# A change to a kernel

A Trainium2 kernel in raw Bass. Each change is traced through the code before it is run; then its result is given, and at the end why.

## The inputs

From the reference program:

~~~python
D_MODEL = 1024
BATCH = 1
SEQ = 256
DEPTH = 1
HEAD_DIM = 64
Q_BLOCK = 128
N_BRANCH = 4
BRANCH_WIDTH = 256
MOBA_HEADS = 4
MOBA_BLOCK = 256
MOBA_TOPK = 3
DIFF_HEADS = 4
DIFF_QK_DIM = 32
DIFF_V_DIM = 2 * DIFF_QK_DIM
SB_HEADS = 4
SWA_Q_HEADS = 4
SWA_KV_HEADS = 2
SWA_WINDOW = 128
REL_BUCKETS = 32
REL_MAX_DIST = 128
N_BIAS_HEADS = MOBA_HEADS + DIFF_HEADS + SWA_Q_HEADS
N_GROUPS = 4
EXPERTS_PER_GROUP = 8
N_EXPERTS = N_GROUPS * EXPERTS_PER_GROUP
EXPERT_TOPK = 2
D_EXPERT = 512
MOE_BLOCK = 128
NORM_EPS = 1e-6
MOBA_COLS = 3 * MOBA_HEADS * HEAD_DIM
DIFF_COLS = DIFF_HEADS * (4 * DIFF_QK_DIM + DIFF_V_DIM)
SB_COLS = 3 * SB_HEADS * HEAD_DIM
SWA_COLS = (SWA_Q_HEADS + 2 * SWA_KV_HEADS) * HEAD_DIM
IN_COLS = MOBA_COLS + DIFF_COLS + SB_COLS + SWA_COLS
kernel_name = "hybrid_gated_moba_diff_stickbreak_swa_hmoe"
_drawn_inputs = setup_inputs
def setup_inputs(seed: int = 0) -> dict:
    key = jax.random.key(seed)
    ks = jax.random.split(key, 24)
    def nrm(k, shape, scale):
        return jax.random.normal(k, shape, jnp.float32) * scale
    return {
        "x": nrm(ks[0], (BATCH, SEQ, D_MODEL), 1.0),
        "rel_bias": nrm(ks[1], (REL_BUCKETS, N_BIAS_HEADS), 0.5),
        "g_mix": 1.0 + nrm(ks[2], (DEPTH, D_MODEL), 0.02),
        "w_in": nrm(ks[3], (DEPTH, D_MODEL, IN_COLS), D_MODEL ** -0.5),
        "diff_lq1": nrm(ks[4], (DEPTH, DIFF_QK_DIM), 0.1),
        "diff_lk1": nrm(ks[5], (DEPTH, DIFF_QK_DIM), 0.1),
        "diff_lq2": nrm(ks[6], (DEPTH, DIFF_QK_DIM), 0.1),
        "diff_lk2": nrm(ks[7], (DEPTH, DIFF_QK_DIM), 0.1),
        "diff_subln": 1.0 + nrm(ks[8], (DEPTH, DIFF_V_DIM), 0.02),
        "swa_sinks": nrm(ks[9], (DEPTH, SWA_Q_HEADS), 1.0),
        "w_gate": nrm(ks[10], (DEPTH, N_BRANCH, D_MODEL, D_MODEL), D_MODEL ** -0.5),
        "w_br": nrm(ks[11], (DEPTH, N_BRANCH, BRANCH_WIDTH, D_MODEL), BRANCH_WIDTH ** -0.5),
        "w_o": nrm(ks[12], (DEPTH, D_MODEL, D_MODEL), D_MODEL ** -0.5),
        "g_ffn": 1.0 + nrm(ks[13], (DEPTH, D_MODEL), 0.02),
        "w_route_group": nrm(ks[14], (DEPTH, D_MODEL, N_GROUPS), D_MODEL ** -0.5),
        "b_route_group": nrm(ks[15], (DEPTH, N_GROUPS), 0.01),
        "w_route_expert": nrm(ks[16], (DEPTH, D_MODEL, N_EXPERTS), D_MODEL ** -0.5),
        "b_route_expert": nrm(ks[17], (DEPTH, N_EXPERTS), 0.01),
        "w1": nrm(ks[18], (DEPTH, N_EXPERTS, D_MODEL, D_EXPERT), D_MODEL ** -0.5),
        "w3": nrm(ks[19], (DEPTH, N_EXPERTS, D_MODEL, D_EXPERT), D_MODEL ** -0.5),
        "w2": nrm(ks[20], (DEPTH, N_EXPERTS, D_EXPERT, D_MODEL), D_EXPERT ** -0.5),
        "g_final": 1.0 + nrm(ks[21], (D_MODEL,), 0.02),
    }
def setup_inputs(seed=0):
    import zlib
    import numpy as np
    out = dict(_drawn_inputs(seed))
    spreads = {}
    factors = {'diff_subln': 9.782,
     'swa_sinks': 45.652,
     'b_route_group': 64.0,
     'b_route_expert': 4.767,
     'g_final': 7.523,
     'g_ffn': 3.242}
    for name, (base, spread) in spreads.items():
        noise = np.random.default_rng([zlib.crc32(name.encode()), seed]).standard_normal(out[name].shape)
        drawn = base * np.exp(spread * noise) if base else spread * noise
        out[name] = jnp.asarray(drawn.astype(out[name].dtype))
    for name, factor in factors.items():
        out[name] = (out[name] * factor).astype(out[name].dtype)
    return out
~~~

## The kernel

This version passes the check below. Parts that the changes do not touch are left out, as marked.

~~~python
from contextlib import ExitStack
import concourse.bass as bass
from concourse import mybir
F32 = mybir.dt.float32
F32R = mybir.dt.float32r
BF16 = mybir.dt.bfloat16
I32 = mybir.dt.int32
ALU = mybir.AluOpType
ACT = mybir.ActivationFunctionType
AX = mybir.AxisListType.X
P = 128
TOK = 256
NT = TOK // P
D = 1024
KD = D // P
HD = 64
EPS = 1e-6
BANK = 512
NEG = 1.0e30
C_ID, C_SLOT, C_IOTA = 0, 128, 192
C_GE, C_ONE, C_DIAG, C_W = 232, 360, 488, 872
CAP = 64
NG, EPG = 4, 8
NE = NG * EPG
DE = 512
CE = DE // P
PAIRS = NE // 2
BLOCKS = TOK // CAP
UNIT = 4096
RING, RING1 = 10, 5
EXPERT_SLOTS = (0, 8, 9, 1, 2, 3, 5, 4, 6, 7)
PAIR_UNITS = 6
PEEL = 2
STEP = 5
LOOPS = 2
LAST_PIECES = ((1, 0, 0, 0, 4), (1, 0, 0, 4, 8), (1, 2, 0, 0, 4), (1, 2, 0, 4, 8), (1, 4, 2, 0, 2), (1, 4, 2, 2, 4),
# ... lines 37 to 39 left out
PIECED = 2
LAST_COLS = (slice(0, BANK), slice(BANK, BANK + TOK), slice(BANK + TOK, D))
MAP = 3 * P
TILE_COLS = [(0, P), (P, MAP)]
A_, B_, C_BR, D_ = range(4)
QK = dict(Aq=0, Ak=2, Bq1=4, Bq2=5, Bk1=6, Bk2=7, Cq=8, Ck=10, Dq=12, Dk=14)
V_AT = [0, 256, 512, 768]
LAM_INIT = 0.2
LAST_ORDER = (0, 2, 1, 3)
# ... lines 49 to 61 left out
def hybrid_decoder_layer(nc, a, out):
# ... lines 63 to 72 left out
    with ExitStack() as ctx:
        at = [16512]
        def place(name, shape, dt=F32, offset=None):
            size = 2 if dt == BF16 else 4
            for n in shape[1:]:
                size *= n
            if offset is None:
                offset = at[0]
                at[0] += (size + 31) // 32 * 32
            return nc.alloc_sbuf_tensor_at(name, list(shape), dt, offset=offset)
        sem = lambda name: ctx.enter_context(nc.semaphore(name))
        bank = [ctx.enter_context(nc.psum_tensor(f"bank{i}", [P, BANK], F32)) for i in range(8)]
# ... lines 85 to 149 left out
        bmask = place("bmask", [12, MAP], offset=shared + 7168 + 64 + 1536)
        dvec = place("dvec", [12, MAP], offset=shared + 7168 + 64 + 3072)
        at[0] = ring_at + 4 * UNIT
        qk = place("qk", [P, 15, TOK])
        bias = place("bias", [P, 12, TOK])
        prob0 = place("prob0", [P, 2, MAP])
        prob = (prob0, prob1)
        assert at[0] <= ring_at + 3 * 4 * UNIT
# ... lines 158 to 187 left out
        dram_vec = nc.dram_tensor("dram_vec", (12, MAP), F32, kind="Internal").ap()
# ... lines 189 to 191 left out
        slot_no = cst[:, C_SLOT:C_SLOT + CAP]
        names = """cst small wr late scratch biasT hk tr1 dvec lamx lame proj projA projD scores sread norm probs
            maps logs ptps dd pt gate tanh pv oev bsq brms ob oTps oTs br mrg first_half bf x1 x2 squared
            half0 half1 scaled rs h2T hkh hkl total mTps mTh mTl hTh hTl high low wo h2ps lg_ps eg sums e2 asg
# ... lines 196 to 200 left out
        def split_count(xi, k):
            return 4 + 2 * (xi - 1) + k // 4 + 1 if xi else k // 2 + 1
        def parts(xi, piece):
            u = where[split[xi]]
            size = 4 if xi else 2
            ks = slice(size * piece, size * piece + size)
            cols = slice(BANK - TOK, BANK) if split[xi] == ("in", 5, 0) else slice(0, BANK)
            w = units[u % RING1][:].rearrange("p (k n) -> p k n", k=KD)
            return w[:, ks, cols], high[xi % 2][:, ks, cols], low[u % RING1][:, ks, cols]
        def part_free(eng, xi):
            if xi >= 2:
                kind, i, n = split[xi - 2]
                if kind == "in":
                    eng.wait_ge(s["proj"], ends[i])
                else:
                    eng.wait_ge(s["gate"], 4 * i + 2 * n + 2)
        def high_part(act, xi, piece):
            if xi == 0 and piece < 2:
                act.wait_ge(s["first_half"], 16)
            else:
                arrived(act, where[split[xi]])
            if split[xi] == ("in", 4, 0):
                act.wait_ge(s["queries"], 16 * 4)
            part_free(act, xi)
            w, hi, lo = parts(xi, piece)
            nc.scalar.activation(hi, w, ACT.Copy).then_inc(s["high"], 1)
        def low_part(eng, ops, xi, piece):
            eng.wait_ge(s["high"], split_count(xi, (4 if xi else 2) * piece))
            w, hi, lo = parts(xi, piece)
            ops.tensor_tensor(lo, w, hi.bitcast(F32), ALU.subtract).then_inc(s["low"], 1)
        def branch_parts(b):
            u = where[("br", b, 0)]
            k = u % RING1
            return u, units[k][:, 0:2 * D].rearrange("p (c n) -> p c n", c=2), br_high[k][:], br_low[k][:]
        def moe_sems(tag):
            ns = "P Pw gat xT A B sg hid hTp STp hT ST gs Y yh y0 y1 comb".split()
            return {n: sem(f"s_{tag}_{n}") for n in ns}
# ... lines 238 to 240 left out
        def arrived(eng, unit):
            eng.wait_ge(s_unit[unit % RING1], 16 * (unit // RING1 + 1))
        def slot_of(n):
            return EXPERT_SLOTS[n % RING]
        def unit_value(n, i=0):
            k = slot_of(n)
            first = EXPERT_SLOTS.index(k)
            return i * (16 * PAIR_UNITS * STEP // RING) + 16 * (slot_uses[k] + (n - first) // RING + 1)
        def free_of(n, i=0):
            p, r = divmod(n, PAIR_UNITS)
            p = i * STEP + p
            return ((main["A"], p + 1), (main["B"], p + 1), (main["Y"], 2 * p + 2))[r // 2]
        def expert_source(r, expert):
            w = (a["w1"], a["w3"], a["w2"])[r // 2]
            e = expert + r % 2
            rows = CE if r >= 4 else KD
            return w[0, bass.ds(e, 1)].rearrange("e (p k) n -> p (e k) n", p=P, k=rows)
        def unit_view(k, r):
            return units[k][:].rearrange("p (k n) -> p k n", k=(CE if r >= 4 else KD))
        def banked(first, cols):
            n = cols.start // BANK
            return bank[first + n][:, cols.start - n * BANK:cols.stop - n * BANK]
        def last_bank(piece):
            return banked(6, LAST_COLS[piece]) if piece < 2 else bank[5][:, 0:TOK]
        def turned_part(b, c):
            return bank[c][:, 0:TOK] if b == D_ else bank[7][:, c * TOK:(c + 1) * TOK]
        def halves_turned(b, c):
            return b + 1 + (c if b == D_ else 0)
        def branch_bank(b, j):
            return bank[(6, 7, 2, 3)[j] if b == D_ else 6 + j % 2]
        block = ctx.enter_context(nc.Block())
        @block.sync
        def _(sp):
# ... lines 274 to 277 left out
            def router_loads():
                sp.dma_start(gffn[:], a["g_ffn"][0].rearrange("(p k) -> p k", k=KD)).then_inc(s["wr"], 16)
                sp.dma_start(wr[:, :, 0:NG], a["w_route_group"][0].rearrange("(p k) n -> p k n", k=KD)).then_inc(s["wr"], 16)
                sp.dma_start(wr[:, :, NG:], a["w_route_expert"][0].rearrange("(p k) n -> p k n", k=KD)).then_inc(s["wr"], 16)
                sp.dma_start(rbias[:, 0:NG], a["b_route_group"][0].partition_broadcast(P)).then_inc(s["wr"], 16)
                sp.dma_start(rbias[:, NG:], a["b_route_expert"][0].partition_broadcast(P)).then_inc(s["wr"], 16)
            def small_loads():
                sp.dma_start(relb[:], a["rel_bias"]).then_inc(s["small"], 16)
                sp.dma_start(onehot[:], a["bucket_onehot"]).then_inc(s["small"], 16)
                sp.dma_start(bmask[:], a["bias_mask"]).then_inc(s["small"], 16)
                for i, n in enumerate(("diff_lq1", "diff_lk1", "diff_lq2", "diff_lk2")):
                    sp.dma_start(lqk[:, i // 2, i % 2, :], a[n][0].partition_broadcast(P)).then_inc(s["small"], 16)
                sp.dma_start(sub[:], a["diff_subln"][0].partition_broadcast(P)).then_inc(s["small"], 16)
                sp.dma_start(sinks[:], a["swa_sinks"][0].partition_broadcast(P)).then_inc(s["small"], 16)
                sp.dma_start(cst[:, C_GE:], a["constants"][:, C_GE:]).then_inc(s["tri"], 16)
            def released(u):
                kind, i, n = stream[u]
                if kind == "in":
                    sp.wait_ge(s["proj"], ends[i])
                elif kind == "gate":
                    sp.wait_ge(s["gate"], 4 * i + 2 * n + 2)
                elif kind == "br":
                    sp.wait_ge(s["br"], 4 * i + 4)
                else:
                    sp.wait_ge(s["wo"], 2 + 2 * i)
            w_in = a["w_in"][0].rearrange("(p k) n -> p k n", k=KD)
            w_o = a["w_o"][0].rearrange("(p k) n -> p k n", k=KD)
            for u, (kind, i, n) in enumerate(stream):
# ... lines 306 to 308 left out
                if kind == "in":
# ... lines 310 to 312 left out
                    if i == 4:
                        for place_of, head in enumerate((0, 2, 1, 3)):
                            to = dst[:, :, TOK + place_of * HD:TOK + (place_of + 1) * HD]
                            head_cols = src[:, :, TOK + head * HD:TOK + (head + 1) * HD]
                            sp.dma_start(to, head_cols).then_inc(s["queries"], 16)
                        src, dst = src[:, :, 0:TOK], dst[:, :, 0:TOK]
# ... lines 319 to 335 left out
            def load_expert_unit(n, i=0, loop=False):
# ... lines 337 to 346 left out
                else:
                    sp.wait_ge(*free_of(n - RING, i))
                p, r = divmod(n, PAIR_UNITS)
                sp.dma_start(unit_view(slot_of(n), r), expert_source(r, (i * STEP + p) * 2)).then_inc(s_unit[slot_of(n)], 16)
            head = 2 * PAIR_UNITS
            for n in range(RING):
                load_expert_unit(n)
            for half in range(2):
                for n in (RING, RING + 1):
                    if half == 0:
                        sp.wait_ge(s["half_up"], 1)
                    else:
                        sp.wait_ge(*free_of(n - RING))
                    part = (slice(None), slice(2 * half, 2 * half + 2), slice(None))
                    r = n % PAIR_UNITS
                    dst, src = unit_view(slot_of(n), r)[part], expert_source(r, 2)[part]
                    sp.dma_start(dst, src).then_inc(s_unit[slot_of(n)] if half else s["early"], 16)
            assert head == RING + 2
            span = STEP * PAIR_UNITS
            with sp.Fori(0, LOOPS) as i:
                for n in range(head, head + span):
                    load_expert_unit(n, i, loop=True)
            count = PAIRS * PAIR_UNITS
            for n in range(head + LOOPS * span, count - PIECED * PAIR_UNITS):
                load_expert_unit(n)
            sp.wait_ge(s["pos"], 1)
            sp.dma_start(gfin[:], a["g_final"].partition_broadcast(P)).then_inc(s["late"], 16)
            for i, (before_last, r, n_half, k0, k1) in enumerate(LAST_PIECES):
                cols = slice(None) if n_half == 2 else slice(n_half * BANK, (n_half + 1) * BANK)
                n0 = count - (before_last + 1) * PAIR_UNITS + r
                for n in (n0, n0 + 1):
# ... lines 378 to 390 left out
            for t in range(NT):
                for n in range(2):
                    sp.wait_ge(*((s[("half0", "half1")[t]], 1) if n == 0 else (s["scaled"], t + 1)))
                    cols = slice(n * BANK, (n + 1) * BANK)
                    sp.dma_start(out[0, t * P:(t + 1) * P, cols], xg[:, t, cols]).then_inc(s["stored"], 16)
            sp.wait_ge(s["stored"], 16 * 2 * NT)
        @block.gpsimd
        def _(pool):
            pool.wait_ge(s["dvec"], 1)
            pool.dma_start(dram_vec, dvec[:]).then_inc(s["scratch"], 16)
            pool.wait_ge(s["scratch"], 16)
            pool.dma_start(bias[:], bass.AP(dram_vec.tensor, 0, [[1, P], [MAP, 12], [1, TOK]])).then_inc(s["biasT"], 16)
            for t in range(NT):
                for n in range(2):
# ... lines 405 to 412 left out
        def _(act):
            chain = [0]
            def link(ins):
                chain[0] += 1
                ins.then_inc(s["chain_a"], 1)
                act.wait_ge(s["chain_a"], chain[0])
            def root(n, src, scale, dst, done):
                act.wait_ge(s["sums"], n)
                nc.scalar.activation(dst, src, ACT.Sqrt, bias=eps, scale=scale).then_inc(done, 1)
# ... lines 422 to 428 left out
            def block_out(i):
                unit, col, kind, to, scale = blocks[i]
                src = bank[i % 8][:, 0:TOK]
                if kind in "TK":
                    return qk[:, to, :], src, scale
                if kind == "V":
                    return vv[:, to[1], V_AT[to[0]]:V_AT[to[0]] + 256], src, scale
                return vv[:, :, V_AT[3]:V_AT[3] + P], src.rearrange("p (t n) -> p t n", t=NT), scale
# ... lines 437 to 457 left out
            def exponentials(st):
                b, h = divmod(st, 4)
                par = st % 2
                pr = prob[par]
# ... lines 462 to 466 left out
                else:
                    act.wait_ge(s["sread"], st + 1)
                if b == C_BR:
                    link(nc.scalar.activation(pr[:, 1, :], pr[:, 0, :], ACT.Abs))
                    link(nc.scalar.activation(pr[:, 1, :], pr[:, 1, :], ACT.Exp, scale=-1.0))
                    return
                for mp in range(2 if b == B_ else 1):
                    for t, (c0, c1) in enumerate(TILE_COLS):
                        last = nc.scalar.activation(pr[:, mp, c0:c1], pr[:, mp, c0:c1], ACT.Exp, scale=-1.0,
                                                    bias=nm[:, par, mp, t:t + 1], accum_out=lsum[:, par, mp, t:t + 1])
                last.then_inc(s["maps"] if b == B_ else s["probs"], 1)
            def keys_on_rows(st):
                if st >= 1:
                    act.wait_ge(s["pv"], st)
                if st // 4 == C_BR:
                    act.wait_ge(s["dd"], st % 4 + 1)
                    nc.scalar.activation(pT[:], prob[st % 2][:, 0, :], ACT.Exp).then_inc(s["pt"], 1)
                else:
                    act.wait_ge(s["ptps"], st + 1)
                    nc.scalar.activation(pT[:], bank[2][:, 0:MAP], ACT.Copy).then_inc(s["pt"], 1)
            def turned_high(b, c=1):
                act.wait_ge(s["oTps"], halves_turned(b, c))
                if b >= 1:
                    act.wait_ge(s["br"], 4 * b)
                if b == D_:
                    nc.scalar.activation(oT_hi[:, c, :], turned_part(b, c), ACT.Copy).then_inc(s["oTh"], 1)
                else:
                    nc.scalar.activation(oT_hi[:].rearrange("p c t -> p (c t)"), bank[7][:], ACT.Copy).then_inc(s["oTh"], 1)
            exponentials(0)
            for st in range(16):
                b, h = divmod(st, 4)
                ahead = st + 1 if st < 15 else None
                keys_on_rows(st)
                if b == C_BR and h == 0:
                    turned_high(1)
                if ahead:
                    exponentials(ahead)
                if b in (B_, D_) and h == 0:
                    turned_high(b - 1)
                if ahead and ahead // 4 == C_BR:
                    l = prob[ahead % 2][:, 1, :]
                    nc.scalar.activation(l, l, ACT.Ln, bias=unit1).then_inc(s["logs"], 1)
# ... lines 509 to 516 left out
                if st == 15:
                    turned_high(D_, 0)
                n, t = divmod(h, 2)
                act.wait_ge(s["gate"], st + 1)
                if b >= 1:
# ... lines 522 to 532 left out
            for j in range(4):
                t, i = divmod(j, 2)
                act.wait_ge(s["mTps"], j + 1)
                nc.scalar.activation(hT_hi[:, 4 * i:4 * i + 4, t * P:(t + 1) * P],
                                     bank[j][:].rearrange("p (k t) -> p k t", k=4), ACT.Copy, scale=0.5).then_inc(s["mTh"], 1)
            link(nc.scalar.activation(warm, unit1, ACT.Sqrt))
            def second_part(t):
                act.wait_ge(s["hkl"], 2 * t + 1)
                nc.scalar.activation(hk_2[:, t, :, :], rest[:, t, :, :], ACT.Copy).then_inc(s["hkh"], 1)
# ... lines 542 to 573 left out
            def first_half_squared(done):
                for t in range(NT):
                    nc.scalar.activation(rest[:, t, 0:4, :], bank[2 * t][:].rearrange("p (k q) -> p k q", q=P), ACT.Square,
                                         accum_out=ss4[:, t, 0:1]).then_inc(done, 1)
# ... lines 578 to 614 left out
        def _(dve):
            chain = [0]
            def link(ins):
                chain[0] += 1
                ins.then_inc(s["chain_d"], 1)
                dve.wait_ge(s["chain_d"], chain[0])
            def squares(t, junk):
                nc.vector.tensor_tensor_reduce(out=junk, in0=x[:, t, :], in1=x[:, t, :], scale=1.0, scalar=0.0,
                                               op0=ALU.mult, op1=ALU.add, accum_out=ss[:, t:t + 1]).then_inc(s["sums"], 1)
            def normalise(t, n, done):
                dve.wait_ge(s["rms"], n)
                link(nc.vector.reciprocal(rs[:, t:t + 1], rs[:, t:t + 1]))
                nc.vector.tensor_scalar(hk[:, t, :, :], x[:, t, :].rearrange("p (q k) -> p k q", k=KD),
                                        rs[:, t:t + 1], None, ALU.mult).then_inc(done, 1)
# ... lines 629 to 645 left out
            dve.wait_ge(s["table"], 1)
            nc.vector.tensor_tensor(dvec[:], bank[7][0:12, 0:MAP], bmask[:], ALU.add).then_inc(s["dvec"], 1)
            dve.wait_ge(s["tri"], 16)
            nc.vector.tensor_scalar(before_bf[:], at_or_after, -1.0, 1.0, ALU.mult, ALU.add).then_inc(s["bf"], 1)
# ... lines 650 to 658 left out
            def block_out(i):
                unit, col, kind, to, scale = blocks[i]
                src = bank[i % 8][:, 0:TOK]
                if kind in "TK":
                    return qk[:, to, :], src, scale
                if kind == "V":
                    return vv[:, to[1], V_AT[to[0]]:V_AT[to[0]] + 256], src, scale
                return vv[:, :, V_AT[3]:V_AT[3] + P], src.rearrange("p (t n) -> p t n", t=NT), scale
# ... lines 667 to 675 left out
            def biased(par, mp, src, table):
                for t, (c0, c1) in enumerate(TILE_COLS):
                    keys = bias[:, table, 127::-1] if t == 0 else bias[:, table, 255::-1]
                    last = nc.vector.tensor_tensor_reduce(out=prob[par][:, mp, c0:c1], in0=src[:, c0:c1], in1=keys,
                                                          scale=1.0, scalar=4.0 * NEG, op0=ALU.add, op1=ALU.min,
                                                          accum_out=nm[:, par, mp, t:t + 1])
                return last
            def front(st):
                b, h = divmod(st, 4)
                par = st % 2
                dve.wait_ge(s["scores"], st + 1)
                if st >= 2:
                    dve.wait_ge(s["pt"], st - 1)
                if b == B_:
                    biased(par, 0, bank[0], 4 + h)
                    biased(par, 1, bank[1], 4 + h).then_inc(s["sread"], 1)
                elif b == C_BR:
                    nc.vector.tensor_tensor(prob[par][:, 0, :], bank[par][:, 0:MAP], cst[:, C_DIAG:C_DIAG + MAP],
                                            ALU.add).then_inc(s["sread"], 1)
                else:
                    biased(par, 0, bank[par], h if b == A_ else 8 + h).then_inc(s["sread"], 1)
                    if b == D_:
                        dve.wait_ge(s["sread"], st + 1)
                        nc.vector.tensor_scalar(nm[:, par, 0, :], nm[:, par, 0, :], nsink[:, h:h + 1], None,
                                                ALU.min).then_inc(s["norm"], 1)
            def difference(st):
# ... lines 702 to 705 left out
                link(nc.vector.tensor_scalar(lsum[:, par, 1, :], lsum[:, par, 1, :], neg_lam, None, ALU.mult))
                for t, (c0, c1) in enumerate(TILE_COLS):
                    link(nc.vector.tensor_scalar(pr[:, 1, c0:c1], pr[:, 1, c0:c1], lsum[:, par, 1, t:t + 1],
                                                 None, ALU.mult))
                for t, (c0, c1) in enumerate(TILE_COLS):
                    last = nc.vector.scalar_tensor_tensor(out=pr[:, 0, c0:c1], in0=pr[:, 0, c0:c1],
                                                          scalar=lsum[:, par, 0, t:t + 1], in1=pr[:, 1, c0:c1],
                                                          op0=ALU.mult, op1=ALU.add)
                last.then_inc(s["probs"], 1)
            def softplus(st):
                pr = prob[st % 2]
                dve.wait_ge(s["logs"], st % 4 + 1)
                nc.vector.scalar_tensor_tensor(out=pr[:, 1, :], in0=pr[:, 0, :], scalar=0.0, in1=pr[:, 1, :],
                                               op0=ALU.max, op1=ALU.add).then_inc(s["probs"], 1)
            def log_weights(st):
                pr = prob[st % 2]
                dve.wait_ge(s["ptps"], st + 1)
                nc.vector.tensor_tensor(pr[:, 0, :], pr[:, 0, :], bank[2][:, 0:MAP], ALU.subtract).then_inc(s["dd"], 1)
            def head_output(st):
                b, h = divmod(st, 4)
                par = st % 2
                if b in (A_, D_):
                    dve.wait_ge(s["probs"], st + 1)
                    if b == D_:
# ... lines 730 to 742 left out
            def head_squares_summed():
                dve.wait_ge(s["oev"], 8)
                sq = head_squares[:].rearrange("p c (g d) -> p (c g) d", d=HD)
                link(nc.vector.tensor_tensor(sq, heads, heads, ALU.mult))
                nc.vector.tensor_reduce(rms, sq, AX, ALU.add).then_inc(s["bsq"], 1)
            def head_norms_end():
                dve.wait_ge(s["brms"], 1)
                link(nc.vector.reciprocal(rms, rms))
                link(nc.vector.tensor_tensor(heads, heads, rms.unsqueeze(2).broadcast_to([P, 8, HD]), ALU.mult))
                nc.vector.tensor_tensor(heads, heads, sub[:].unsqueeze(1).broadcast_to([P, 8, HD]),
                                        ALU.mult).then_inc(s["ob"], 1)
            def turned(b, c=1):
                dve.wait_ge(s["oTh"], halves_turned(b, c))
                if b == D_:
                    nc.vector.tensor_tensor(oT_lo[:, c, :], turned_part(b, c), oT_hi[:, c, :].bitcast(F32),
                                            ALU.subtract).then_inc(s["oTs"], 1)
                else:
                    nc.vector.tensor_tensor(oT_lo[:].rearrange("p c t -> p (c t)"), bank[7][:],
                                            oT_hi[:].bitcast(F32).rearrange("p c t -> p (c t)"),
                                            ALU.subtract).then_inc(s["oTs"], 1)
            def merge(b, j):
                n, t = divmod(LAST_ORDER[j] if b == D_ else j, 2)
                cols = slice(n * BANK, (n + 1) * BANK)
                chunk = sig[:, t, cols]
                dve.wait_ge(s["br"], 4 * b + j + 1)
# ... lines 768 to 777 left out
            for st in range(16):
                b, h = divmod(st, 4)
                ahead = st + 1 if st < 15 else None
                if ahead:
                    front(ahead)
                if b == C_BR:
                    log_weights(st)
                if b >= 1 and h == 0:
# ... lines 786 to 795 left out
                if b >= 1 and st < 15:
                    merge(b - 1, h)
                if ahead and ahead // 4 == C_BR and ahead != 8:
                    softplus(ahead)
                if st == 7:
# ... lines 801 to 810 left out
            def merged_low(t):
                for i in range(2):
                    dve.wait_ge(s["mTh"], 2 * t + i + 1)
                    ks, rows = slice(4 * i, 4 * i + 4), slice(t * P, (t + 1) * P)
                    nc.vector.scalar_tensor_tensor(out=hT_lo[:, ks, rows], in0=bank[2 * t + i][:].rearrange("p (k t) -> p k t", k=4),
                                                   scalar=0.5, in1=hT_hi[:, ks, rows].bitcast(F32),
                                                   op0=ALU.mult, op1=ALU.subtract).then_inc(s["mTl"], 1)
            turned(D_, 1)
# ... lines 819 to 826 left out
            def add_product(t, n):
                dve.wait_ge(s["wo"], 2 * n + t + 1)
                cols = slice(n * BANK, (n + 1) * BANK)
                return nc.vector.tensor_tensor(x[:, t, cols], x[:, t, cols], bank[4 + 2 * t + n][:], ALU.add)
            for t in range(NT):
                link(add_product(t, 0))
            for t in range(NT):
                add_product(t, 1).then_inc(s["x1"], 1)
                for i in range(2):
# ... lines 836 to 838 left out
                    dve.wait_ge(s["h2ps"], 2 * t + i + 1)
                    ks = slice(4 * i, 4 * i + 4)
                    nc.vector.tensor_tensor(h2T[:, ks, t * P:(t + 1) * P], bank[2 * t + i][:].rearrange("p (k t) -> p k t", k=4),
                                            gffn[:, ks].unsqueeze(2).broadcast_to([P, 4, P]), ALU.mult).then_inc(s["h2T"], 1)
            V = nc.vector
# ... lines 844 to 846 left out
            R = NG + NE
# ... lines 848 to 885 left out
            def picks(z, p, pair, first=False):
                if not first:
                    dve.wait_ge(z["gat"], 2 * p)
                    dve.wait_ge(z["STp"], p)
                V.tensor_tensor(pick[:].rearrange("p t (g s) -> p t g s", g=2),
                                slot[:, :, bass.ds(2 * pair, 2)].unsqueeze(3).broadcast_to([P, NT, 2, CAP]),
                                slot_no.unsqueeze(1).unsqueeze(1).broadcast_to([P, NT, 2, CAP]),
                                ALU.is_equal).then_inc(z["P"], 1)
            def gates_of_pair(z, p, pair, first=False):
                if not first:
                    dve.wait_ge(z["STp"], p)
                V.tensor_copy(pair_gate[:], gate3[:, :, bass.ds(2 * pair, 2), :]).then_inc(z["Pw"], 1)
            def turned_picks(z, p, first=False, to=pickT):
                dve.wait_ge(z["STp"], p + 1)
                if not first:
                    dve.wait_ge(z["hid"], p)
                    if to is pickT:
                        dve.wait_ge(z["comb"], p)
                V.tensor_copy(to[:].rearrange("p t q -> p (t q)"), bank[6][:, 0:TOK]).then_inc(z["ST"], 1)
                V.tensor_tensor_reduce(out=gate_sum[:].rearrange("p t g c -> p (t g c)"), in0=bank[6][:, TOK:TOK + 12],
                                       in1=own_gate[:].rearrange("p t g c -> p (t g c)"), scale=1.0, scalar=0.0,
                                       op0=ALU.mult, op1=ALU.add, accum_out=slot_gate[:]).then_inc(z["gs"], 1)
            def gathered(z, p, first=False):
                for half in range(2):
                    dve.wait_ge(z["gat"], 2 * p + half + 1)
                    if not first:
                        dve.wait_ge(z["B"], p)
                    V.tensor_tensor(xT[:, 4 * half:4 * half + 4, :],
                                    bank[6 + half][:].rearrange("p (k q) -> p k q", k=4),
                                    gffn[:, 4 * half:4 * half + 4].unsqueeze(2).broadcast_to([P, 4, P]),
                                    ALU.mult).then_inc(z["xT"], 1)
            def hidden(z, p, first=False):
                dve.wait_ge(z["sg"], p + 1)
                dve.wait_ge(z["B"], p + 1)
                dve.wait_ge(z["gs"], p + 1)
                if not first:
                    dve.wait_ge(z["hTp"], p)
                V.scalar_tensor_tensor(out=hid[:], in0=sg[:], scalar=slot_gate[:], in1=bank[5][:],
                                       op0=ALU.mult, op1=ALU.mult).then_inc(z["hid"], 1)
            def outputs(z, p, first=False):
                if not first:
                    dve.wait_ge(z["comb"], p)
                for n in range(2):
                    dve.wait_ge(z["yh"], 2 * p + n + 1)
                    cols = slice(n * BANK, (n + 1) * BANK)
                    V.tensor_tensor(y_lo[:, cols], bank[6 + n][:], y_hi[:, cols].bitcast(F32),
                                    ALU.subtract).then_inc((z["y0"], z["y1"])[n], 1)
            def experts(p, first=False, last=False):
                gates_of_pair(main, p, p, first)
                turned_picks(main, p, first, last_pickT if last else pickT)
                if not last:
                    picks(main, p + 1, p + 1)
                hidden(main, p, first)
                if not last:
                    gathered(main, p + 1)
                    outputs(main, p, first)
# ... lines 942 to 969 left out
            def first_half_weighted(squared, done):
                for t in range(NT):
                    dve.wait_ge(squared, t + 1)
                    V.tensor_tensor(xg[:, t, 0:BANK], bank[2 * t][:], gfin[:, 0:BANK], ALU.mult).then_inc(done, 1)
# ... lines 974 to 1009 left out
        def _(pe):
            mm = nc.tensor.matmul
            pe.wait_ge(s["cst"], 32)
            for t in range(NT):
                pe.wait_ge(s["hk"], t + 1)
                for k in range(KD):
                    c = (k % 2) * TOK + t * P
                    last = nc.tensor.transpose(bank[4 + k // 2][:, c:c + P], hk[:, t, k, :], ident)
                    if t == NT - 1 and k % 2:
                        last.then_inc(s["tr1"], 1)
            def three(dst, a_hi, a_lo, b_hi, b_lo, first, last):
                mm(dst, a_hi, b_hi, start=first, stop=False)
                mm(dst, a_hi, b_lo, start=False, stop=False)
                return mm(dst, a_lo, b_hi, start=False, stop=last)
            def project(i, t, ks):
                u, col, kind, to, scale = blocks[i]
                hi, lo = high[u % 2], low[u % RING1]
                dst = bank[i % 8]
                for k in ks:
                    pe.wait_ge(s["hTl"], k // 2 + 1)
                    pe.wait_ge(s["low"], split_count(u, k))
                    go = (k == 0, k == KD - 1)
                    if kind == "T":
                        c = slice(col, col + P)
                        last = three(dst[:, 0:TOK], hi[:, k, c], lo[:, k, c], hT_hi[:, k, :], hT_lo[:, k, :], *go)
                    else:
                        rows = slice(t * P, (t + 1) * P)
                        to_cols = rows if kind == "W" else slice(0, TOK)
                        c = slice(col, col + (P if kind == "W" else TOK))
                        last = three(dst[:, to_cols], hT_hi[:, k, rows], hT_lo[:, k, rows], hi[:, k, c], lo[:, k, c], *go)
                return last
            for quarter in range(4):
                for i in range(ends[0]):
                    last = project(i, None, range(2 * quarter, 2 * quarter + 2))
                    if quarter == 3:
                        last.then_inc(s["proj"], 1)
            pe.wait_ge(s["small"], 16 * 9)
            mm(bank[7][0:12, 0:MAP], relb[:], onehot[:], start=True, stop=True).then_inc(s["table"], 1)
            for i in range(ends[0], len(blocks)):
                kind, to = blocks[i][2:4]
                if i == 7:
                    pe.wait_ge(s["dvec"], 1)
                if i >= 8:
                    pe.wait_ge((s["projA"], s["projD"])[i % 2], (i - 8) // 2 + 1)
                for t in range(NT) if kind == "W" else [to[1] if kind == "V" else None]:
                    last = project(i, t, range(KD))
                last.then_inc(s["proj"], 1)
            nb = len(blocks)
            for b in (0, 4):
                i = max(i for i in range(nb) if i % 8 == b)
                pe.wait_ge((s["projA"], s["projD"])[i % 2], i // 2 + 1)
            def qk_rows(b, h):
                half = slice((h % 2) * HD, (h % 2) * HD + HD)
                if b == A_:
                    return [(QK["Aq"] + h // 2, QK["Ak"] + h // 2, half)]
                if b == B_:
                    rows = slice(32 * h, 32 * h + 32)
                    return [(QK["Bq1"], QK["Bk1"], rows), (QK["Bq2"], QK["Bk2"], rows)]
                if b == C_BR:
                    return [(QK["Cq"] + h // 2, QK["Ck"] + h // 2, half)]
                return [(QK["Dq"] + h % 2, QK["Dk"], slice((h // 2) * HD, (h // 2) * HD + HD))]
            def scores(st):
                b, h = divmod(st, 4)
                if st >= 1:
                    pe.wait_ge(s["sread"], st)
                maps = qk_rows(b, h)
                for i, (qb, kb, r) in enumerate(maps):
                    dst = bank[i if b == B_ else st % 2]
                    if b == C_BR:
                        mm(dst[:, 0:TOK], qk[r, kb, 0:P], qk[r, qb, :], start=True, stop=True)
                        last = mm(dst[:, TOK:MAP], qk[r, kb, P:TOK], qk[r, qb, P:TOK], start=True, stop=True)
                    else:
                        mm(dst[:, 0:P], qk[r, qb, 0:P], qk[r, kb, 0:P], start=True, stop=True)
                        last = mm(dst[:, P:MAP], qk[r, qb, P:TOK], qk[r, kb, :], start=True, stop=True)
                last.then_inc(s["scores"], 1)
            def gate_half(st, half):
                b, h = divmod(st, 4)
                n, t = divmod(h, 2)
                xi = split.index(("gate", b, n))
                hi, lo = high[xi % 2], low[where[split[xi]] % RING1]
                pe.wait_ge(s["low"], split_count(xi, 4 * half))
                if half == 0 and st >= 2:
                    pe.wait_ge(s["tanh"], st - 1)
                rows = slice(t * P, (t + 1) * P)
                for k in range(4 * half, 4 * half + 4):
                    last = three(bank[4 + st % 2][:], hT_hi[:, k, rows], hT_lo[:, k, rows], hi[:, k, :], lo[:, k, :],
                                 k == 0, k == KD - 1)
                if half:
                    last.then_inc(s["gate"], 1)
            def middle(st):
                pe.wait_ge(s["probs"], st + 1)
                if st >= 1:
                    pe.wait_ge(s["pt"], st)
                if st // 4 == C_BR:
                    mm(bank[2][:, 0:MAP], at_or_after, prob[st % 2][:, 1, :], start=True, stop=False, skip_group_check=True)
                    last = mm(bank[2][:, P:TOK], ones, prob[st % 2][:, 1, TOK:MAP], start=False, stop=True,
                              skip_group_check=True)
                else:
                    for c in range(3):
                        last = nc.tensor.transpose(bank[2][:, c * P:(c + 1) * P], prob[st % 2][:, 0, c * P:(c + 1) * P],
                                                   ident)
                last.then_inc(s["ptps"], 1)
            def values(st):
                b, h = divmod(st, 4)
                pe.wait_ge(s["pt"], st + 1)
                if st >= 1:
                    pe.wait_ge(s["oev"], st)
                c = V_AT[b] + (h if b != D_ else h // 2) * HD
                mm(bank[3][:, 0:HD], pT[:, 0:P], vv[:, 0, c:c + HD], start=True, stop=True)
                mm(bank[3][:, HD:2 * HD], pT[:, P:TOK], vv[:, 0, c:c + HD], start=True, stop=False)
                mm(bank[3][:, HD:2 * HD], pT[:, TOK:MAP], vv[:, 1, c:c + HD], start=False, stop=True).then_inc(s["pv"], 1)
            def turn(b, halves=range(2)):
                if b == B_:
                    pe.wait_ge(s["ob"], 1)
                pe.wait_ge(s["oev"], 4 * b + 2 * halves[-1] + 2)
                if b == D_:
                    pe.wait_ge(s["sread"], 16)
                elif b >= 1:
                    pe.wait_ge(s["mrg"], 4 * b)
                for c in halves:
                    for t in range(NT):
                        last = nc.tensor.transpose(turned_part(b, c)[:, t * P:(t + 1) * P], o[:, t, c * P:(c + 1) * P], ident)
                last.then_inc(s["oTps"], 1)
            def branch(b, j, halves=range(2)):
                n, t = divmod(LAST_ORDER[j] if b == D_ else j, 2)
                u, w, hi, lo = branch_parts(b)
                pe.wait_ge(s["brl"], b + 1)
                pe.wait_ge(s["oTs"], halves_turned(b, halves[-1]))
                if b == D_ and j >= 2:
                    pe.wait_ge((s["pt"], s["oev"])[j % 2], 16)
                elif 4 * b + j >= 2:
                    pe.wait_ge(s["mrg"], 4 * b + j - 1)
                rows, cols = slice(t * P, (t + 1) * P), slice(n * BANK, (n + 1) * BANK)
                for c in halves:
                    last = three(branch_bank(b, j)[:], oT_hi[:, c, rows], oT_lo[:, c, rows], hi[:, c, cols], lo[:, c, cols],
                                 c == 0, c == 1)
                if c == 1:
                    last.then_inc(s["br"], 1)
            scores(0)
            for st in range(16):
                b, h = divmod(st, 4)
                gate_half(st, 0)
                if st < 15:
                    scores(st + 1)
                else:
                    turn(D_, [0])
                if st == 0:
                    pe.wait_ge(s["projA"], (nb + 1) // 2)
                    pe.wait_ge(s["projD"], nb // 2)
                middle(st)
                if b in (B_, D_) and h == 0:
                    turn(b - 1)
                gate_half(st, 1)
                if b == C_BR and h == 0:
                    turn(1)
                values(st)
                if b >= 1 and st < 15:
                    branch(b - 1, h)
                if st == 14:
                    branch(b - 1, 3)
            branch(D_, 0, [0])
            turn(D_, [1])
            branch(D_, 1, [0])
            def turn_tile(t, rows, done):
                for i in range(2):
                    for kk in range(4):
                        k_th = rows[:, t, :].rearrange("p (q k) -> p k q", k=KD)[:, 4 * i + kk, :]
                        last = nc.tensor.transpose(bank[2 * t + i][:, kk * P:(kk + 1) * P], k_th, ident)
                    last.then_inc(done, 1)
            def out_product(t, n, ks=range(KD)):
                xi = split.index(("wo", n, 0))
                hi, lo = high[xi % 2], low[where[split[xi]] % RING1]
                rows = slice(t * P, (t + 1) * P)
                for k in ks:
                    pe.wait_ge(s["mTl"], 2 * t + k // 4 + 1)
                    pe.wait_ge(s["low"], split_count(xi, k))
                    last = three(bank[4 + 2 * t + n][:], hT_hi[:, k, rows], hT_lo[:, k, rows], hi[:, k, :], lo[:, k, :],
                                 k == 0, k == KD - 1)
                if ks[-1] == KD - 1:
                    last.then_inc(s["wo"], 1)
            def route(t, ks=range(KD)):
                for k in ks:
                    pe.wait_ge(s["h2T"], 2 * t + k // 4 + 1)
                    last = mm(bank[4 + t][:, 0:NG + NE], h2T[:, k, t * P:(t + 1) * P], wr[:, k, :],
                              start=(k == 0), stop=(k == KD - 1))
                if ks[-1] == KD - 1:
                    last.then_inc(s["lg_ps"], 1)
            branch(D_, 0, [1])
            branch(D_, 1, [1])
# ... lines 1199 to 1230 left out
            def gather_half(z, p, half):
                for k in range(4 * half, 4 * half + 4):
                    c = (k % 4) * P
                    for t in range(NT):
                        for i, part in enumerate((hk_1, hk_2, hk_3)):
                            last = mm(bank[6 + half][:, c:c + P], part[:, t, k, :], pick[:, t, :],
                                      start=(t == 0 and i == 0), stop=(t == NT - 1 and i == 2))
                last.then_inc(z["gat"], 1)
            def gather(z, p, half, first=False):
                if half == 0:
                    pe.wait_ge(z["P"], p + 1)
                    if not first:
                        pe.wait_ge(z["gs"], p)
                gather_half(z, p, half)
# ... lines 1245 to 1258 left out
            def turn_hidden(z, p):
                pe.wait_ge(z["hid"], p + 1)
                for c in range(CE):
                    c_th = hid[:].rearrange("p (q c) -> p c q", c=CE)[:, c, :]
                    last = nc.tensor.transpose(bank[4][:, c * P:(c + 1) * P], c_th, ident)
                last.then_inc(z["hTp"], 1)
            def turn_picks(z, p):
                pe.wait_ge(z["Pw"], p + 1)
                for t in range(NT):
                    mm(bank[6][:, t * P:(t + 1) * P], pick[:, t, :], ident_bf[:], start=True, stop=True)
                    last = mm(bank[6][:, TOK + 6 * t:TOK + 6 * t + 6], pick[:, t, :],
                              pair_gate[:, t, :, :].rearrange("p g c -> p (g c)"), start=True, stop=True)
                last.then_inc(z["STp"], 1)
            def down_last(z, p, slots, here, piece, cs):
                cols = LAST_COLS[piece]
                for c in cs:
                    here(4, (piece > 0) * CE + c)
                    for g in range(2):
                        rhs = units[slots[4 + g]][:].rearrange("p (c n) -> p c n", c=CE)
                        last = mm(last_bank(piece)[g * CAP:(g + 1) * CAP, :], hidT[:, c, g * CAP:(g + 1) * CAP],
                                  rhs[:, c, cols], start=(c == 0), stop=(c == CE - 1))
                if c == CE - 1:
                    last.then_inc(z["Y"], 1)
            def combine_last(z, p, piece):
                cols = LAST_COLS[piece]
                pe.wait_ge((z["y0"], z["y1"], z["y1"])[piece], p + max(piece, 1))
                for t in range(NT):
                    mm(banked(2 * t, cols), last_pickT[:, t, :], y_hi[:, cols], start=False, stop=False, skip_group_check=True)
                    mm(banked(2 * t, cols), last_pickT[:, t, :], y_lo[:, cols], start=False, stop=True,
                       skip_group_check=True).then_inc(s["total"], 1)
            def down(z, p, slots, here, fresh=True, by_rows=False):
                pe.wait_ge(z["hT"], p + 1)
                steps = [n * CE + c for c in range(CE) for n in range(2)] if by_rows else range(2 * CE)
                for step in steps:
                    n, c = divmod(step, CE)
                    if c == 0 and fresh:
                        pe.wait_ge(z["xT"], 2 * p + 3 + n)
# ... lines 1296 to 1302 left out
            def combine(z, p, halves=range(2)):
                pe.wait_ge(z["ST"], p + 1)
                for n in halves:
                    pe.wait_ge((z["y0"], z["y1"])[n], p + 1)
                    cols = slice(n * BANK, (n + 1) * BANK)
                    for t in range(NT):
                        mm(bank[2 * t + n][:], pickT[:, t, :], y_hi[:, cols], start=False, stop=False, skip_group_check=True)
                        last = mm(bank[2 * t + n][:], pickT[:, t, :], y_lo[:, cols], start=False, stop=False,
                                  skip_group_check=True)
                if n == 1:
                    last.then_inc(z["comb"], 1)
# ... lines 1314 to 1316 left out
                def here(r, step):
                    if before_last is not None:
                        for piece, (pair, matrix, n_half, k0, k1) in enumerate(LAST_PIECES):
                            if pair == before_last and r == matrix and step == CE * (n_half % 2) + k0:
                                pe.wait_ge(s_last[piece], 32)
                    elif step == 0:
                        for q in (r, r + 1):
                            pe.wait_ge(s_unit[slots[q]], unit_value(n0 + q, i))
                        if n0 + r == RING:
                            pe.wait_ge(s["early"], 32)
# ... lines 1327 to 1376 left out
                        def here(r, step):
                            for w in (r, r + 1) if step == 0 else ():
                                pe.wait_ge(s_over_unit[w], 16 * q + 16)
# ... lines 1380 to 1389 left out
_INS = ["x", "rel_bias", "g_mix", "w_in", "diff_lq1", "diff_lk1", "diff_lq2", "diff_lk2", "diff_subln", "swa_sinks",
        "w_gate", "w_br", "w_o", "g_ffn", "w_route_group", "b_route_group", "w_route_expert", "b_route_expert",
        "w1", "w3", "w2", "g_final"]
def _constants():
# ... lines 1394 to 1404 left out
    c[:, C_DIAG + 2 * P:C_DIAG + 3 * P] = diag
    dist = np.arange(MAP) - (P - 1)
    n = np.maximum(dist, 0)
    large = 16 + (np.log(np.maximum(n, 1) / 16) / math.log(128 / 16) * 16).astype(np.int32)
    bucket = np.where(n < 16, n, np.minimum(large, 31))
    onehot = np.zeros((32, MAP), np.float32)
    seen = (dist >= 0) & (dist < TOK)
    onehot[bucket[seen], np.nonzero(seen)[0]] = -1.0
    mask = np.zeros((12, MAP), np.float32)
    mask[:, dist < 0] = NEG
    mask[8:, dist >= 128] = NEG
    return {"constants": c, "bucket_onehot": onehot, "bias_mask": mask}
def kernel(**inputs):
# ... lines 1418 to 1422 left out
    for name, value in list(inputs.items()) + list(_constants().items()):
        v = np.ascontiguousarray(value)
        arrays[f"in_{name}"] = v
        args[name] = nc.dram_tensor(f"in_{name}", v.shape, mybir.dt.from_np(v.dtype), kind="ExternalInput").ap()
    out = nc.dram_tensor("out", (1, TOK, D), F32, kind="ExternalOutput").ap()
# ... lines 1428 to 1430 left out
~~~

## The check

Each version is built for the chip and then run in the instruction-level simulator with its race detector on. The run must end, and the outputs must be finite and agree with the reference within bounds. A version can fail by a data race, a semaphore race, a deadlock, NaN or inf, wrong values, a read of memory that it has not written, or a refusal by the build. The simulator fills memory that was never written with NaN and refuses most reads of bytes that still belong to an earlier tile.

## Change 1, to the kernel above

~~~diff
--- before.py
+++ after.py
@@ -1082,6 +1082,28 @@
                         mm(dst[:, 0:P], qk[r, qb, 0:P], qk[r, kb, 0:P], start=True, stop=True)
                         last = mm(dst[:, P:MAP], qk[r, qb, P:TOK], qk[r, kb, :], start=True, stop=True)
                 last.then_inc(s["scores"], 1)
+            def scores_of_two(st):
+                b, h = divmod(st, 4)
+                if st >= 1:
+                    pe.wait_ge(s["sread"], st)
+                for t in range(NT):
+                    for head in range(2):
+                        qb, kb, r = qk_rows(b, h + head)[0]
+                        dst, c0, c1 = bank[head], *TILE_COLS[t]
+                        rows = slice(t * P, (t + 1) * P)
+                        if b == C_BR:
+                            c0, c1 = ((0, TOK), (TOK, MAP))[t]
+                            last = mm(dst[:, c0:c1], qk[r, kb, rows], qk[r, qb, t * P:TOK], start=True, stop=True)
+                        else:
+                            last = mm(dst[:, c0:c1], qk[r, qb, rows], qk[r, kb, 0:(t + 1) * P], start=True, stop=True)
+                        if t:
+                            last.then_inc(s["scores"], 1)
+            def scores_ahead(st):
+                if st // 4 in (A_, C_BR):
+                    if st % 2 == 0:
+                        scores_of_two(st)
+                else:
+                    scores(st)
             def gate_half(st, half):
                 b, h = divmod(st, 4)
                 n, t = divmod(h, 2)
@@ -1145,12 +1167,12 @@
                                  c == 0, c == 1)
                 if c == 1:
                     last.then_inc(s["br"], 1)
-            scores(0)
+            scores_ahead(0)
             for st in range(16):
                 b, h = divmod(st, 4)
                 gate_half(st, 0)
                 if st < 15:
-                    scores(st + 1)
+                    scores_ahead(st + 1)
                 else:
                     turn(D_, [0])
                 if st == 0:
~~~

### Trace

1. Hunks, in order.
- Hunk 1 adds `scores_of_two(st)`. It waits `sread >= st` only if `st >= 1`, writes bank 0 for head h and bank 1 for head h+1, reads `qk`, and increments `scores` once per head at t = 1.
- Hunk 1 also adds `scores_ahead(st)`: for A_ and C_BR, even `st` issues both heads and odd `st` issues nothing; B_ and D_ keep `scores(st)`.
- Hunk 2 turns `scores(0)` into `scores_ahead(0)` and `scores(st + 1)` into `scores_ahead(st + 1)`.

2. Operands of the new matmuls. For A, t = 0 gives columns 0:128, q rows 0:128 and keys 0:128. t = 1 gives 128:384, q 128:256 and keys 0:256, which is 256 wide. For C, t = 0 gives 0:256 with keys 0:128 against queries 0:256; t = 1 gives 256:384 with keys 128:256 against queries 128:256. These match the products of `scores`. K is 64 rows and each output is inside a 2 KiB bank. The operands are legal and the values equal the old ones.

3. Do two row tiles meet in one bank? Head h uses partitions 0-63 and head h+1 partitions 64-127, through `half = slice((h % 2) * HD, ...)`. The Trainium skill's PSUM page says different row tiles must not write one bank together. Here `dst = bank[head]` separates them: lower rows go to bank 0, upper rows to bank 1. Within a bank, both matmuls use the same row tile and disjoint columns with `start=True`, and neither accumulates later, so the cleared bits do no harm.

4. Count of `scores`. `scores_ahead(0)` adds 2 (heads 0 and 1). Trip st = 0 calls `scores_ahead(1)`: nothing. Trip 1 calls `scores_of_two(2)`, to 4. Trip 2 adds nothing. Trips 3 to 6 issue B heads 4 to 7, to 8. Trip 7 issues 8 and 9, trip 9 issues 10 and 11, to 12, and trips 11 to 14 issue 12 to 15, to 16. `front(st)` waits `scores >= st + 1`. Head 0's increment is attached to its t = 1 matmul, after its t = 0 matmul, and head 1's comes later on the same in-order engine, so value st+1 always means that head st is complete.

5. Bank reuse in later trips. `scores_of_two(2)` waits `sread >= 2`, so fronts 0 (bank 0) and 1 (bank 1) have read. `scores_of_two(8)` waits `sread >= 8`: B head 7 read banks 0 and 1 and increments after the second read. `scores_of_two(10)` waits 10, covering fronts 8 and 9. `scores(12)` waits 12. Every one of these waits covers both banks, because the pair starts only when all earlier fronts are counted.

6. Could a cycle form? DVE reaches `front(2)` in its trip 1 and waits `scores >= 3` and `pt >= 1`. PE's trip 1 needs `sread >= 2`, given by `front(1)` in DVE's trip 0, which needs only `scores >= 2`, already issued before PE's loop. Trip 9's wait for `sread >= 10` is met by `front(9)` in DVE's trip 8; that front needs `pt >= 8`, from head 7, finished by PE earlier. No cycle shows in the printed lines.

7. The first call is different: `st` is 0, so `if st >= 1` skips every wait, and bank 1 is written straight away. Before the change, bank 1 was first written by `scores(1)`, behind `sread >= 1`. What held bank 1 before that?

8. Blocks: 15 of kind T or K fill `qk`, three V ranges take two tiles each, and W is one, so 22, i = 0 to 21. This agrees with 15·128 + 3·256 + 128 = 2816 columns. Block i goes to `bank[i % 8]`, and bank 1 holds blocks 1, 9 and 17. The waits name `(s["projA"], s["projD"])[i % 2]`, so block 17 is counted in `projD`, the DVE's count, as number 17 // 2 + 1 = 9.

9. Which PE wait reaches `projD >= 9` before the new write? The projection loop's largest is for i = 21: (21 - 8) // 2 + 1 = 7, which covers block 13 only. After it, `for b in (0, 4)` picks i = 16 and i = 20, both even: `projA >= 9` and `projA >= 11`. Banks 0 and 4 are covered; bank 1 is not. The wait `pe.wait_ge(s["projD"], nb // 2)` stands inside the loop at st = 0, after `scores_ahead(0)` has been issued.

10. The old code had this closed by `sread >= 1`: `front(0)` follows the evacuations in DVE's in-order stream, so its increment comes after DVE's read of block 17. The new order loses that edge for bank 1. ACT's `projA` count says nothing about DVE's read.

11. Could an indirect edge remain? PE waits `low` for blocks 20 and 21. If DVE made that unit's low part after evacuating block 17, the read would be ordered. The caller of `low_part` and the body of `projection_blocks` are left out. The matching high part waits only for its unit's load and for `proj >= ends[i]` of the unit two before, 16 by four blocks per unit, whereas block 17's evacuation needs its own completion, so the printed dependencies do not demand such an order.

12. Is the data for head 1 ready? `qk_rows(A_, 1)` names blocks `Aq + 0` and `Ak + 0`, the same as head 0, only partitions 64-127. Those were written before `scores(0)` read them previously. Heads 2 and up come after the full `projA` and `projD` waits of trip 0. The second operand pair raises no new question.

13. Effect of the gap: PE writes bank 1 columns 0:128 and 128:384 while DVE may be copying `bank[1][:, 0:TOK]` of block 17 out. The bytes overlap in 0:256 in the same bank and quadrants, a read and a write with no semaphore edge in the printed lines. A late DVE would also copy scores into the projection. Timing may usually put the copy first, blocks 18 to 21 lying between, yet a race detector judges the ordering rather than the time.

14. Weighing. Counts, shapes, row tiles, later bank reuse and progress hold. The one open place is the first write of bank 1, lacking `projD >= 9`. Only an order in unseen lines could close it. The forecast is a data race on PSUM bank 1 between PE's head 1 scores and DVE's evacuation of block 17.

Verdict before the run: it fails with a data race (chance of passing: 24 in 100).

### Result

The version failed with a data race.

~~~text
PsumBankConflict: PSUM bank conflict (core 0): PE WRITE(bank1) and the earlier DVE READ(bank1) both use PSUM bank 1, partitions 0-31, and nothing orders them: the earlier instruction is DVE instruction #49 and engine PE is only synchronized with DVE instructions through #48.
Prior Instruction I-1267 : DVE TensorScalarPtr wait:S[s_proj]>=18 out=[dt.float32@vv_108_set+1408:[[1792, 128], [1, 256]]] in=[dt.float32@bank1_set:[[512, 128], [1, 256]], 1] op0=AluOpType.mult reverse0=False op1=AluOpType.bypass reverse1=False apply_transpose=False is_tensor_scalar_addr=False is_scalar_tensor_tensor=False is_tensor_tensor_scan=False negate_second_output=False  update:S[s_projD]++1
Current Instruction I-3176 :  PE Matmult out=[dt.float32@bank1_set:[[512, 128], [1, 128]]] in=[dt.float32@qk_121_set+246272:[[3840, 64], [1, 128]], dt.float32@qk_121_set+245760:[[3840, 64], [1, 128]]] start_tensor_calc=True stop_tensor_calc=True tile_size=(64, 128) tile_position=(64, 0) 
~~~

## Trying a fix

Step 9 found it: the Matmult into bank1 at tile_position=(64, 0) is head 1; DVE's TensorScalarPtr, instruction #49, waiting `s_proj`>=18, is block 17's evacuation. PE is synchronized only through #48. Before `scores_ahead(0)`, `projD >= 9` is required; the pre-loop bank list can supply it.

~~~diff
--- before.py
+++ after.py
@@ -1056,5 +1056,5 @@
                 last.then_inc(s["proj"], 1)
             nb = len(blocks)
-            for b in (0, 4):
+            for b in (0, 1, 4):
                 i = max(i for i in range(nb) if i % 8 == b)
                 pe.wait_ge((s["projA"], s["projD"])[i % 2], i // 2 + 1)
~~~

For bank 1 the loop now picks i = 17, so PE waits for `projD` at 17 // 2 + 1 = 9, the increment on the conflicting read. That evacuation needs only `proj` 18, which PE has issued, so no cycle is expected. Banks 0 and 4 keep their waits, and later pairs wait for all earlier `sread` counts. The remaining risk is an ordering in left-out lines that leaned on a dropped odd-head `sread` wait. Chance of passing: 91 in 100.

The patched version passed the check.

The run confirms that waiting for bank 1's last DVE reader before the loop is enough; it was not run on a chip. The patch cures the fault and keeps the paired issue; head 0's scores give up starting before block 17 is copied out. "needs only `proj` 18" is too narrow: DVE is in order, so its earlier instructions, partly in left-out lines, count too. No other open place shows in the printed lines.

## Why change 1 failed

The deciding rule, that accesses of one bank and quadrant by two engines must be ordered, is in the Trainium skill's PSUM page. Before the change, the first scores in bank 1 were those of `scores(1)`, behind `sread >= 1`. That this wait put them after block 17's evacuation is inferred, since the call of `front(0)` is left out; the printed fact is that the version passed. By that page an overlap on a chip means `PSUM_COLLISION` and mostly wrong data for the reader; a still later DVE would copy scores into `vv`.

The trace in hindsight. The forecast was right. Steps 8 to 10 decided it: the earlier waits on `projD` reach seven, and block 17's evacuation is the ninth on that count. Step 11 rested on left-out lines, the value 16 for `ends[i]` being inferred, and left an indirect order open; the message settles that doubt, since PE is synchronized with DVE through #48 and the read is #49, one instruction beyond. Step 13's pair is the reported one. The patched version's pass bears out step 14: the missing `projD >= 9` was the one open place.

To carry over. When a first call starts writing a PSUM bank that a later, guarded call used to write first, find the last access of that bank by another engine and check that a wait before the new write, direct or through a chain of waits, can pass only after that access.
